# A change to a kernel

A Trainium2 kernel in Tile for eight cores. Each change is traced through the code before it is run; then its result is given, and at the end why.

## The inputs

From the reference program:

~~~python
D_MODEL = 2048
BATCH = 1
SEQ = 512
DEPTH = 1
HEAD_DIM = 64
ATT_WIDTH = 1024
RWKV_WIDTH = 1024
MIX_WIDTH = ATT_WIDTH + RWKV_WIDTH
N_ATT_HEADS = ATT_WIDTH // HEAD_DIM
N_RWKV_HEADS = RWKV_WIDTH // HEAD_DIM
DIL_PATTERNS = ((128, 1), (512, 4), (2048, 16))
ATT_BLOCK = 128
ROPE_THETA = 10000.0
DECAY_LORA = 64
AAA_LORA = 64
GATE_LORA = 160
NORM_EPS = 1e-5
LNX_EPS = 64e-5
SHIFT_WIDTH = 3 * RWKV_WIDTH + DECAY_LORA + AAA_LORA + GATE_LORA
IN_WIDTH = 4 * ATT_WIDTH + SHIFT_WIDTH + RWKV_WIDTH
kernel_name = 'hymba_rwkv7_dilated_attention_hybrid'
_first_inputs = setup_float32
_narrow_inputs = setup_float32
~~~

The reference program's inputs, by name, type and shape, before any split over the cores:

~~~text
x: bfloat16 [1, 512, 2048]
norm_g: bfloat16 [1, 2048]
w_in: bfloat16 [1, 2048, 8480]
shift_mu: bfloat16 [1, 3360]
w0: bfloat16 [1, 1024]
w2: bfloat16 [1, 64, 1024]
a0: bfloat16 [1, 1024]
a2: bfloat16 [1, 64, 1024]
g2: bfloat16 [1, 160, 1024]
k_k: bfloat16 [1, 1024]
k_a: bfloat16 [1, 1024]
r_k: bfloat16 [1, 16, 64]
lnx_g: bfloat16 [1, 1024]
lnx_b: bfloat16 [1, 1024]
w_out: bfloat16 [1, 2048, 2048]
final_g: bfloat16 [2048]
~~~

## The kernel

This version passes the check below.

~~~python
import math
import ml_dtypes
import numpy as np
import concourse.bass as bass
from concourse import mybir
BF = mybir.dt.bfloat16
F32 = mybir.dt.float32
AF = mybir.ActivationFunctionType
ALU = mybir.AluOpType
AX = mybir.AxisListType
G8 = [list(range(8))]
EIGHT = ("core_a", "core_b", "hbm")
C = 64
NCH = 8
KAPPA = 0.5 * math.exp(-0.5)
def input_shard_spec():
    return {
        "w0": (None, EIGHT),
        "w2": (None, None, EIGHT),
        "a0": (None, EIGHT),
        "a2": (None, None, EIGHT),
        "g2": (None, None, EIGHT),
        "k_k": (None, EIGHT),
        "k_a": (None, EIGHT),
        "r_k": (None, EIGHT, None),
        "lnx_g": (None, EIGHT),
        "lnx_b": (None, EIGHT),
    }
def _bf_consts():
    p = np.arange(128)
    h, s = p // 64, p % 64
    parts = {}
    parts["identc"] = 0.625 * np.eye(128)
    parts["stack"] = (s[:, None] == np.arange(64)[None, :]).astype(np.float32)
    rot = np.zeros((128, 128), np.float32)
    for m in range(128):
        if m % 64 < 32:
            rot[m + 32, m] = -1.0
        else:
            rot[m - 32, m] = 1.0
    parts["rotk"] = rot
    same = (h[:, None] == h[None, :]).astype(np.float32)
    parts["cstack"] = parts["stack"] - 1.0 / 64
    t = s
    ma = -1.0 * same * (s[:, None] < t[None, :])
    mr = same * (s[:, None] <= t[None, :])
    parts["maskar"] = np.concatenate([ma, mr], axis=1)
    for lv in range(1, 7):
        b, hb = 2**lv, 2 ** (lv - 1)
        parts[f"lm{lv}"] = (
            same
            * ((s[:, None] // b) == (t[None, :] // b))
            * ((s[:, None] // hb) % 2 == 0)
            * ((t[None, :] // hb) % 2 == 1)
        )
    rel = p[:, None] + 384 - np.arange(512)[None, :]
    n = (
        ((rel >= 0) & (rel <= 128)).astype(np.float32)
        + ((rel >= 0) & (rel % 4 == 0))
        + ((rel >= 0) & (rel % 16 == 0))
    )
    parts["abias"] = np.where(n > 0, np.log(np.maximum(n, 1.0)) / 0.625, -1e30)
    return parts
def _f32_consts():
    p = np.arange(128)
    parts = {}
    inv = 10000.0 ** (-np.arange(0, 64, 2, dtype=np.float32) / 64.0)
    ang = np.arange(512, dtype=np.float32)[None, :] * inv[p % 32][:, None]
    parts["cos"] = np.cos(ang)
    parts["sin"] = np.sin(ang)
    return parts
def _pack(parts, dt):
    off, o = {}, 0
    for k, v in parts.items():
        off[k] = (o, v.shape[1])
        o += v.shape[1]
    return np.concatenate([np.asarray(v, np.float32) for v in parts.values()], axis=1).astype(dt), off
def kernel(tc, ins, outs):
    nc = tc.nc
    x = ins["x"][0]
    W = ins["w_in"][0]
    WO = ins["w_out"][0]
    out = outs[0][0]
    cb_np, cbo = _pack(_bf_consts(), ml_dtypes.bfloat16)
    cf_np, cfo = _pack(_f32_consts(), np.float32)
    idf_d = nc.inline_tensor(np.eye(128).astype(np.float32), name="idfconst")
    pair_np = (np.arange(128)[:, None] // 2 == np.arange(128)[None, :] // 2).astype(np.float32)
    pair_d = nc.inline_tensor(pair_np, name="pairconst")
    mk_d = nc.inline_tensor(np.repeat((np.arange(8) > 0).astype(np.float32)[:, None], 128, axis=1), name="mkconst")
    id_d = nc.inline_tensor(np.eye(128).astype(ml_dtypes.bfloat16), name="idconst")
    cb_d = nc.inline_tensor(cb_np, name="cbconst")
    cf_d = nc.inline_tensor(cf_np, name="cfconst")
    from contextlib import ExitStack
    with ExitStack() as es:
        P = es.enter_context(tc.sbuf_pool(name="main", bufs=1))
        P2 = es.enter_context(tc.sbuf_pool(name="rot2", bufs=2))
        P4 = es.enter_context(tc.sbuf_pool(name="rot4", bufs=4))
        P3 = es.enter_context(tc.sbuf_pool(name="rot3", bufs=3))
        PWT = es.enter_context(tc.sbuf_pool(name="wts", bufs=3))
        PW = es.enter_context(tc.psum_pool(name="pwork", bufs=3))
        PA = es.enter_context(tc.psum_pool(name="patt", bufs=2))
        PP = es.enter_context(tc.psum_pool(name="pproj", bufs=2))
        PO = es.enter_context(tc.psum_pool(name="py", bufs=1))
        def wk(shape=(128, 512), dt=F32):
            return PW.tile(list(shape), dt, name="wk", tag="wk")
        def wa(shape=(128, 512), dt=F32):
            return PA.tile(list(shape), dt, name="wa", tag="wa")
        pid = nc.sync.partition_id()
        cb = P.tile([128, cb_np.shape[1]], BF, name="cb")
        cf = P.tile([128, cf_np.shape[1]], F32, name="cf")
        def cB(k):
            o, n = cbo[k]
            return cb[:, o : o + n]
        def cF(k):
            o, n = cfo[k]
            return cf[:, o : o + n]
        identt = P.tile([128, 128], BF, name="identt")
        ident = identt[:]
        xo = P.tile([128, 1024], BF, name="xo", tag="T1")
        xp = P.tile([16, 128], BF, name="xp")
        mk = P.tile([128, 1], F32, name="mk")
        pairs = P.tile([128, 128], F32, name="pairs")
        nc.sync.dma_start(out=xo[:], in_=x[bass.ds(pid * 64, 64), :].rearrange("t (h c) -> (t h) c", h=2))
        eps = P.tile([128, 1], F32, name="eps")
        nc.vector.memset(eps[:], 1e-5)
        ones16 = P.tile([16, 128], F32, name="ones16")
        nc.vector.memset(ones16[:], 1.0)
        rr = P.tile([128, 2], F32, name="rr")
        nc.scalar.activation(out=rr[:, 0:1], in_=eps[:], func=AF.Sqrt)
        nc.sync.dma_start(out=xp[:], in_=x[bass.ds((pid * 64 + 511) % 512, 1), :].rearrange("o (k p) -> (o k) p", p=128))
        nc.scalar.dma_start(out=ident, in_=id_d[:, :])
        nc.scalar.dma_start(out=pairs[:], in_=pair_d[:, :])
        identf = P.tile([128, 128], F32, name="identf")
        gnrow = P.tile([16, 128], BF, name="gnrow")
        vrow = P.tile([16, 128], BF, name="vrow")
        nc.scalar.dma_start(out=gnrow[:], in_=ins["norm_g"][0].rearrange("(k p) -> k p", p=128))
        nc.scalar.dma_start(out=identf[:], in_=idf_d[:, :])
        mu = ins["shift_mu"][0]
        MU_R, MU_K, MU_V, MU_L, W0_, A0_, KK_, KA_, RK_, LG_, LB_ = 0, 1, 2, 3, 6, 7, 8, 9, 10, 11, 12
        nc.sync.dma_start(
            out=vrow[0:3, :], in_=mu[0:3072].rearrange("(a n) -> a n", a=3)[:, bass.ds(pid * 128, 128)])
        nc.gpsimd.dma_start(out=vrow[3:5, :], in_=mu[3072:3328].rearrange("(a n) -> a n", a=2))
        nc.gpsimd.dma_start(out=vrow[5:6, :], in_=mu[3232:3360].rearrange("(a n) -> a n", a=1))
        for i, k_ in ((KK_, "k_k"), (W0_, "w0"), (A0_, "a0"), (KA_, "k_a"), (LG_, "lnx_g"), (LB_, "lnx_b")):
            nc.gpsimd.dma_start(out=vrow[i : i + 1, :], in_=ins[k_][:, :])
        nc.gpsimd.dma_start(out=vrow[RK_ : RK_ + 1, :], in_=ins["r_k"].rearrange("o h c -> o (h c)"))
        xrt = P.tile([128, 8 * 512 + 32], F32, name="xr")
        xres = P.tile([128, 4, 256], BF, name="xres")
        def load_w(base, n, nm, dyn=True, parts=2, after=None):
            t = PWT.tile([128, 16, n], BF, name=nm, tag="w") if dyn else P.tile([128, 16, n], BF, name=nm, tag="L")
            if after is not None:
                nc.vector.tensor_copy(out=t[0:1, 0:16:8, 0:1], in_=after)
            src = (W[:, bass.ds(pid * n + base, n)] if dyn else W[:, base : base + n]).rearrange("(k p) n -> p k n", p=128)
            st = 16 // parts
            for i in range(parts):
                nc.sync.dma_start(out=t[:, i * st : i * st + st, :], in_=src[:, i * st : i * st + st, :])
            return t
        U0 = 4096
        w_lora = load_w(U0 + 3072, 288, "w_lora", dyn=False, parts=2)
        nc.sync.dma_start(out=mk[:], in_=mk_d[bass.ds(pid, 1), :].rearrange("o p -> p o"))
        w_u_k = PWT.tile([128, 16, 128], BF, name="w_uk", tag="w")
        uk_src = W[:, bass.ds(pid * 128 + U0 + 1024, 128)].rearrange("(k p) n -> p k n", p=128)
        def load_uk(a):
            for h in range(2):
                q = 8 * h + 4 * a
                nc.sync.dma_start(out=w_u_k[:, q : q + 4, :], in_=uk_src[:, q : q + 4, :])
        load_uk(0)
        w2p = P.tile([128, 128], BF, name="w2p")
        a2p = P.tile([128, 128], BF, name="a2p")
        g2a = P.tile([128, 128], BF, name="g2a")
        g2b = P.tile([128, 128], BF, name="g2b")
        nc.gpsimd.memset(w2p[:], 0.0)
        nc.gpsimd.memset(a2p[:], 0.0)
        nc.gpsimd.memset(g2b[:], 0.0)
        nc.sync.dma_start(out=w2p[0:64, :], in_=ins["w2"][0])
        nc.sync.dma_start(out=a2p[64:128, :], in_=ins["a2"][0])
        ps_gn = wk((128, 16))
        nc.tensor.matmul(ps_gn[:], lhsT=gnrow[:], rhs=ident[0:16, 0:16], start=True, stop=True)
        gf = P.tile([128, 16], F32, name="gf")
        nc.vector.tensor_copy(out=gf[:], in_=ps_gn[:])
        mhalf = P.tile([128, 8], F32, name="mhalf")
        nc.gpsimd.memset(mhalf[:], -0.5)
        ones_f = P.tile([128, 512], BF, name="ones_f")
        nc.gpsimd.memset(ones_f[:], 1.0)
        AR = P.tile([128, NCH, 3, 128], BF, name="AR")
        Bbd = P.tile([128, NCH, 128], BF, name="Bbd")
        Kbd = P.tile([128, NCH, 128], BF, name="Kbd")
        Vbd = P.tile([128, NCH, 128], BF, name="Vbd")
        Ybd = P.tile([128, NCH, 128], BF, name="Ybd")
        kz = P.tile([128, 2, 512], BF, name="kz")
        for tt_ in (AR, Bbd, Kbd, Vbd, Ybd, kz):
            nc.vector.memset(tt_[:], 0.0)
        nc.gpsimd.tensor_copy(out=AR[:, :, 2, :], in_=ident.unsqueeze(1).to_broadcast([128, NCH, 128]))
        front = es.enter_context(ExitStack())
        front.enter_context(tc.manual_schedule(engines={mybir.EngineType.PE, mybir.EngineType.Pool, mybir.EngineType.DVE, mybir.EngineType.Activation}))
        st = P.tile([128, 513], F32, name="st")
        nc.gpsimd.memset(st[:, 0:1], 0.0)
        hsel = P.tile([128, 2], BF, name="hsel")
        nc.gpsimd.memset(hsel[:], 0.0)
        nc.gpsimd.memset(hsel[0:64, 0:1], 1.0)
        nc.gpsimd.memset(hsel[64:128, 1:2], 1.0)
        brk = P.tile([128, 128], BF, name="brk")
        nc.gpsimd.memset(brk[:], 0.0)
        nc.gpsimd.memset(brk[0:64, 0:64], 1.0)
        nc.gpsimd.memset(brk[64:128, 64:128], 1.0)
        sxj = P.tile([128, 1024], BF, name="sxj", tag="T3")
        ssx = P.tile([128, 1], F32, name="ssx")
        spx = P.tile([16, 1], F32, name="spx")
        spj = P.tile([16, 128], BF, name="spj")
        nc.scalar.activation(out=sxj[:], in_=xo[:], func=AF.Square, accum_out=ssx[:])
        nc.scalar.activation(out=spj[:], in_=xp[:], func=AF.Square, accum_out=spx[:])
        ps_s = wk((128, 2))
        nc.tensor.matmul(ps_s[:, 0:1], lhsT=pairs[:], rhs=ssx[:], start=True, stop=True)
        nc.tensor.matmul(ps_s[:, 1:2], lhsT=ones16[:], rhs=spx[:], start=True, stop=True)
        nc.scalar.activation(out=rr[:], in_=ps_s[:], func=AF.Sqrt, scale=1.0 / 2048, bias=eps[:])
        nc.vector.reciprocal(out=rr[:], in_=rr[:])
        tanhw = P.tile([16, 1], F32, name="tanhw")
        nc.scalar.activation(out=tanhw[:], in_=spx[:], func=AF.Tanh)
        ps_p = PP.tile([128, 16], F32, name="psp", tag="proj")
        nc.tensor.matmul(ps_p[:], lhsT=xp[:], rhs=ident[0:16, 0:16], start=True, stop=True)
        xs = P.tile([128, 1024], BF, name="xs", tag="T2")
        ht = P.tile([128, 16, 64], BF, name="ht")
        hl = P.tile([128, 16, 65], BF, name="hl")
        xT = P.tile([128, 4, 8, 4, 64], BF, name="xT")
        lg = P.tile([128, 8, 3, 64], BF, name="lg")
        mga = P.tile([128, 2, 8, 256], BF, name="mga")
        mgr = P.tile([128, 2, 8, 256], BF, name="mgr")
        cc = es.enter_context(tc.collective(replica_groups=G8, shared_outs=[xT[:], lg[:], mga[:], mgr[:], xrt[:]], sems=13))
        free_sems = list(cc.sems)
        def gather(dst, src):
            rv = free_sems.pop(0)
            inc = cc.remote_dma_broadcast_einops(dst, src, remote_sem=rv, repeat="R p f -> S p R f")
            cc.wait_inc(rv, inc, acquire=[dst])
        ps_t = []
        for a in range(2):
            nc.vector.tensor_scalar(out=xs[:, a * 512 : a * 512 + 512], in0=xo[:, a * 512 : a * 512 + 512], scalar1=rr[:, 0:1], scalar2=None, op0=ALU.mult)
            ps_t.append(wk((128, 4, 128), BF))
            for j in range(4):
                nc.tensor.transpose(out=ps_t[a][:, j, :], in_=xs[:, a * 512 + j * 128 : a * 512 + j * 128 + 128], identity=ident)
        for a in range(2):
            for h in range(2):
                q = 2 * h + a
                nc.vector.tensor_tensor(
                    out=ht[:, 4 * q : 4 * q + 4, :], in0=ps_t[a][:].rearrange("p k (t h) -> p k t h", h=2)[:, :, :, h],
                    in1=gf[:, 4 * q : 4 * q + 4].unsqueeze(2).to_broadcast([128, 4, 64]), op=ALU.mult)
                gather(xT[:, q].rearrange("p r k t -> p r (k t)"), ht[:, 4 * q : 4 * q + 4, :].rearrange("p k t -> p (k t)"))
            if a == 0:
                nc.vector.tensor_copy(out=w_u_k[0:1, 4:13:8, 0:1], in_=ht[0:1, 0:16:8, 0:1])
                load_uk(1)
        nc.vector.tensor_tensor(out=rr[:, 1:2], in0=rr[:, 1:2], in1=mk[:], op=ALU.mult)
        nc.vector.scalar_tensor_tensor(out=hl[:, :, 0], in0=ps_p[:], scalar=rr[:, 1:2], in1=gf[:], op0=ALU.mult, op1=ALU.mult)
        nc.vector.tensor_copy(out=hl[:, :, 1:65], in_=ht[:])
        lo = P.tile([128, 3, 64], BF, name="lo")
        psl = PP.tile([128, 3, 65], F32, name="psl", tag="proj")
        lt = P.tile([128, 3, 64], F32, name="lt")
        for b, c0 in ((0, 0), (1, 128), (2, 160)):
            for k in range(16):
                nc.tensor.matmul(psl[:, b, :], lhsT=w_lora[:, k, c0 : c0 + 128], rhs=hl[:, k, :], start=(k == 0), stop=(k == 15))
        ps_v = wk((128, 16))
        nc.tensor.matmul(ps_v[:, 0:13], lhsT=vrow[0:13, :], rhs=ident[0:13, 0:13], start=True, stop=True)
        vf = P.tile([128, 16], F32, name="vf")
        nc.scalar.activation(out=vf[:, 0:13], in_=ps_v[:, 0:13], func=AF.Copy)
        vd = P.tile([128, 16], F32, name="vd")
        nc.gpsimd.tensor_scalar(out=vd[:, 0:6], in0=vf[:, 0:6], scalar1=-1.0, scalar2=1.0, op0=ALU.mult, op1=ALU.add)
        nc.gpsimd.tensor_scalar(out=vd[:, 6:10], in0=vf[:, 6:10], scalar1=0.5, scalar2=None, op0=ALU.mult)
        nc.gpsimd.tensor_scalar(out=vd[:, 15:16], in0=vf[:, KA_ : KA_ + 1], scalar1=-0.5, scalar2=1.0, op0=ALU.mult, op1=ALU.add)
        nc.gpsimd.tensor_scalar(out=brk[:], in0=brk[:], scalar1=vf[:, RK_ : RK_ + 1], scalar2=None, op0=ALU.mult)
        def bc3(t):
            return t[:, MU_L : MU_L + 3].unsqueeze(2).to_broadcast([128, 3, 64])
        lt2 = P.tile([128, 3, 64], F32, name="lt2")
        nc.vector.tensor_tensor(out=lt[:], in0=psl[:, :, 1:65], in1=bc3(vd), op=ALU.mult)
        nc.vector.tensor_tensor(out=lt2[:], in0=psl[:, :, 0:64], in1=bc3(vf), op=ALU.mult)
        nc.vector.tensor_tensor(out=lt[:], in0=lt[:], in1=lt2[:], op=ALU.add)
        nc.scalar.activation(out=lt2[:, 1:3, :], in_=lt[:, 1:3, :], func=AF.Tanh, scale=0.5)
        nc.scalar.activation(out=lo[0:64, 0, :], in_=lt[0:64, 0, :], func=AF.Tanh)
        nc.vector.tensor_copy(out=lo[64:128, 0, :], in_=lt[64:128, 0, :])
        nc.vector.tensor_scalar(out=lo[:, 1:3, :], in0=lt2[:, 1:3, :], scalar1=0.5, scalar2=0.5, op0=ALU.mult, op1=ALU.add)
        gather(lg[:].rearrange("p r a b -> p r (a b)"), lo[:].rearrange("p a b -> p (a b)"))
        w_u_r = load_w(U0, 128, "w_ur", after=lo[0:1, 1:3, 0:1])
        w_q = load_w(0, 128, "w_q")
        nc.sync.dma_start(out=g2a[:], in_=ins["g2"][0][0:128, :])
        nc.vector.tensor_copy(out=cb[0:1, 0:1], in_=lo[0:1, 2, 0:1])
        nc.sync.dma_start(out=cb[:], in_=cb_d[:, :])
        nc.sync.dma_start(out=g2b[96:128, :], in_=ins["g2"][0][128:160, :])
        nc.vector.tensor_copy(out=cf[0:1, 0:1], in_=lo[0:1, 2, 0:1])
        nc.sync.dma_start(out=cf[:], in_=cf_d[:, :])
        w_ka = load_w(1024, 128, "w_ka")
        w_u_v = load_w(U0 + 2048, 128, "w_uv")
        w_zr = load_w(U0 + 3360, 128, "w_zr")
        w_za = load_w(3072, 128, "w_za")
        w_va = load_w(2048, 128, "w_va")
        wo = P.tile([128, 16, 256], BF, name="wo")
        nc.sync.dma_start(out=xres[:], in_=x[:, bass.ds(pid * 256, 256)].rearrange("(i p) c -> p i c", p=128))
        nc.sync.dma_start(out=wo[:], in_=WO[:, bass.ds(pid * 256, 256)].rearrange("(k p) n -> p k n", p=128))
        fg = P.tile([128, 256], BF, name="fg")
        nc.sync.dma_start(out=fg[:], in_=ins["final_g"][bass.ds(pid * 256, 256)].partition_broadcast(128))
        def spread(src, m, dst_ps):
            rex = P2.tile([128, 512], F32, name="rex", tag="f32")
            nc.vector.tensor_copy(out=rex[:].rearrange("p (a b) -> p a b", b=512 // m), in_=src.unsqueeze(2).to_broadcast([128, m, 512 // m]))
            for t in range(4):
                nc.tensor.matmul(dst_ps[:, t * 128 : (t + 1) * 128], lhsT=rex[:, t * 128 : (t + 1) * 128], rhs=identf[:], start=True, stop=True)
        ks_all = [0, 1, 2, 3, 8, 9, 10, 11, 4, 5, 6, 7, 12, 13, 14, 15]
        def proj_part(ps, w, ks):
            for k in ks:
                nc.tensor.matmul(ps[:], lhsT=w[:, k, :], rhs=xT[:, k // 4, :, k % 4, :], start=(k == 0), stop=(k == 15))
        def proj(w, ks=range(16)):
            ps = PP.tile([128, 512], F32, name="proj", tag="proj")
            proj_part(ps, w, ks)
            return ps
        fillers = []
        done = [0.0]
        def fill(ns):
            done[0] += ns
            while done[0] > 0 and fillers:
                cost, fn = fillers.pop(0)
                fn()
                done[0] -= cost
        def proj_fill(w, after, bank=None):
            box = []
            def part(q):
                if q == 0:
                    box.append((bank or PP).tile([128, 512], F32, name="proj", tag="psY" if bank else "proj"))
                proj_part(box[0], w, range(4 * q, 4 * q + 4))
                if q == 3:
                    after(box[0])
            for q in range(4):
                fillers.append((1050, lambda q=q: part(q)))
        def shifted(ps, i, nm, o=None):
            t1 = P2.tile([128, 512], F32, name="t1", tag="f32")
            o = P.tile([128, 512], BF, name=nm) if o is None else o
            nc.scalar.activation(out=t1[:], in_=ps[:], func=AF.Copy, scale=vd[:, i : i + 1])
            nc.gpsimd.tensor_copy(out=o[:, 0:1], in_=t1[:, 0:1])
            nc.vector.scalar_tensor_tensor(
                out=o[:, 1:512], in0=ps[:, 0:511], scalar=vf[:, i : i + 1], in1=t1[:, 1:512], op0=ALU.mult, op1=ALU.add)
            return o
        ps_k = proj(w_u_k, ks_all)
        k0 = shifted(ps_k, MU_K, "k0")
        def lor(b):
            return lg[:, :, b, :]
        ps_w = wk()
        nc.tensor.matmul(ps_w[:], lhsT=w2p[:], rhs=lor(0), start=True, stop=True)
        ps_a = wk()
        nc.tensor.matmul(ps_a[:], lhsT=a2p[:], rhs=lor(0), start=True, stop=True)
        thw = P2.tile([128, 512], F32, name="thw", tag="f32")
        nc.scalar.activation(out=thw[:], in_=ps_w[:], func=AF.Tanh, scale=0.5, bias=vd[:, W0_ : W0_ + 1])
        tha = P.tile([128, 512], BF, name="tha")
        nc.scalar.activation(out=tha[:], in_=ps_a[:], func=AF.Tanh, scale=0.5, bias=vd[:, A0_ : A0_ + 1])
        sq = P4.tile([128, 512], BF, name="sq", tag="b4")
        nc.scalar.activation(out=sq[:], in_=k0[:], func=AF.Square, scale=vf[:, KK_ : KK_ + 1])
        ps_ss = wk((128, 4, 2))
        for t in range(4):
            nc.tensor.matmul(ps_ss[:, t, :], lhsT=sq[:, t * 128 : (t + 1) * 128], rhs=hsel[:], start=True, stop=True)
        nc.vector.tensor_tensor_scan(out=st[:, 1:513], data0=ones_f[:], data1=thw[:], initial=0.0, op0=ALU.add, op1=ALU.add)
        rin = P.tile([128, 8], F32, name="rin")
        nc.vector.tensor_scalar(out=rin[:], in0=ps_ss[:].rearrange("p a b -> p (a b)"), scalar1=1e-24, scalar2=None, op0=ALU.max)
        nc.gpsimd.tensor_tensor(out=rin[:], in0=rin[:], in1=mhalf[:], op=ALU.pow)
        mid = st[:, 0:512].rearrange("p (c t) -> p c t", c=NCH)[:, :, 32:33]
        dd = P.tile([128, NCH, C + 1], F32, name="dd", tag="A")
        for i, j in ((0, 64), (64, 65)):
            nc.vector.tensor_tensor(
                out=dd[:, :, i:j], in0=st[:, i : i + 512].rearrange("p (c t) -> p c t", c=NCH)[:, :, 0 : j - i] if i == 0 else
                st[:, 1:513].rearrange("p (c t) -> p c t", c=NCH)[:, :, 63:64],
                in1=mid.to_broadcast([128, NCH, j - i]), op=ALU.subtract)
        def as_c(t):
            return t[:].rearrange("p (c t) -> p c t", c=NCH)
        Ea = P.tile([128, 512], BF, name="Ea")
        Er = P.tile([128, 512], BF, name="Er")
        Ek = P.tile([128, 512], BF, name="Ek")
        nc.scalar.activation(out=as_c(Ek), in_=dd[:, :, 1:65], func=AF.Exp, scale=KAPPA)
        nc.scalar.activation(out=as_c(Ea), in_=dd[:, :, 0:64], func=AF.Exp, scale=-KAPPA)
        nc.scalar.activation(out=as_c(Er), in_=dd[:, :, 1:65], func=AF.Exp, scale=-KAPPA)
        fd = P.tile([128, 7], F32, name="fd")
        ff = P.tile([128, 7], F32, name="ff")
        nc.vector.tensor_tensor(out=fd[:], in0=mid[:, 1:8, 0], in1=mid[:, 0:7, 0], op=ALU.subtract)
        nc.scalar.activation(out=ff[:], in_=fd[:], func=AF.Exp, scale=-KAPPA)
        ps_r = PP.tile([128, 512], F32, name="proj", tag="proj")
        proj_part(ps_r, w_u_r, range(16))
        ps_rb = wk()
        spread(rin[:], 8, ps_rb)
        km = P4.tile([128, 512], BF, name="km", tag="b4")
        nc.vector.tensor_scalar(out=km[:], in0=tha[:], scalar1=vd[:, KA_ : KA_ + 1], scalar2=vd[:, 15:16], op0=ALU.mult, op1=ALU.add)
        k1 = P.tile([128, 512], BF, name="k1")
        nc.vector.tensor_tensor(out=k1[:], in0=k0[:], in1=km[:], op=ALU.mult)
        av = P4.tile([128, 512], BF, name="av", tag="b4")
        nc.vector.tensor_scalar(out=av[:], in0=tha[:], scalar1=0.5, scalar2=0.5, op0=ALU.mult, op1=ALU.add)
        def bdmul(dst, a, b):
            for h in range(2):
                s_ = slice(h * 64, h * 64 + 64)
                nc.vector.tensor_tensor(
                    out=dst(h), in0=a[s_, :].rearrange("p (c t) -> p c t", c=NCH),
                    in1=b[s_, :].rearrange("p (c t) -> p c t", c=NCH), op=ALU.mult)
        bdmul(lambda h: Kbd[h * 64 : h * 64 + 64, :, h * 64 : h * 64 + 64], k1, Ek)
        r0 = shifted(ps_r, MU_R, "r0")
        bdmul(lambda h: AR[h * 64 : h * 64 + 64, :, 1, h * 64 : h * 64 + 64], r0, Er)
        kkn = P4.tile([128, 512], BF, name="kkn", tag="b4")
        nc.vector.scalar_tensor_tensor(out=kkn[:], in0=k0[:], scalar=vf[:, KK_ : KK_ + 1], in1=ps_rb[:], op0=ALU.mult, op1=ALU.mult)
        bv_ = P4.tile([128, 512], BF, name="bv_", tag="b4")
        nc.vector.tensor_tensor(out=bv_[:], in0=kkn[:], in1=av[:], op=ALU.mult)
        bdmul(lambda h: Bbd[h * 64 : h * 64 + 64, :, h * 64 : h * 64 + 64], bv_, Ek)
        bdmul(lambda h: AR[h * 64 : h * 64 + 64, :, 0, h * 64 : h * 64 + 64], kkn, Ea)
        ps_q = proj(w_q)
        front.close()
        mixr = P.tile([128, 512], BF, name="mixr")
        mixa = P.tile([128, 512], BF, name="mixa")
        def silu2(ps, nm):
            thz = P3.tile([128, 512], F32, name="thz", tag="f32a")
            nc.scalar.activation(out=thz[:], in_=ps[:], func=AF.Tanh, scale=0.5)
            zz = P.tile([128, 512], BF, name=nm)
            nc.vector.scalar_tensor_tensor(out=zz[:], in0=thz[:], scalar=1.0, in1=ps[:], op0=ALU.add, op1=ALU.mult)
            return zz
        gz = P.tile([128, 512], BF, name="gz")
        bo = P.tile([128, 512], BF, name="bo")
        box = {}
        def after_zr(ps):
            box["zz"] = silu2(ps, "zz")
        def gate():
            ps_g = wa()
            nc.tensor.matmul(ps_g[:], lhsT=g2a[:], rhs=lor(1), start=True, stop=False)
            nc.tensor.matmul(ps_g[:], lhsT=g2b[:], rhs=lor(2), start=False, stop=True)
            nc.vector.scalar_tensor_tensor(out=gz[:], in0=box["zz"][:], scalar=0.5, in1=ps_g[:], op0=ALU.mult, op1=ALU.mult)
        def bonus():
            rk = P4.tile([128, 512], BF, name="rk", tag="b4")
            nc.gpsimd.tensor_tensor(out=rk[:], in0=r0[:], in1=k1[:], op=ALU.mult)
            ps_b = wa()
            nc.tensor.matmul(ps_b[:], lhsT=brk[:], rhs=rk[:], start=True, stop=True)
            nc.vector.tensor_tensor(out=bo[:], in0=ps_b[:], in1=v0[:], op=ALU.mult)
            nc.scalar.activation(out=bo[:], in_=bo[:], func=AF.Identity, bias=vf[:, LB_ : LB_ + 1])
        srs = [None, None]
        def ynorm_a(g):
            ysq = P2.tile([128, 4, 64], F32, name="ysq")
            nc.scalar.activation(out=ysq[:], in_=psY[g], func=AF.Square)
            rsd = P2.tile([128, 4], F32, name="rsd")
            nc.vector.tensor_reduce(out=rsd[:], in_=ysq[:], axis=AX.X, op=ALU.add)
            nc.vector.tensor_scalar(out=rsd[:], in0=rsd[:], scalar1=1.0 / 64, scalar2=64e-5, op0=ALU.mult, op1=ALU.add)
            nc.gpsimd.tensor_tensor(out=rsd[:], in0=rsd[:], in1=mhalf[:, 0:4], op=ALU.pow)
            gs = slice(4 * g, 4 * g + 4)
            nc.vector.tensor_copy(out=Ybd[0:64, gs, 0:64], in_=psY[g][0:64])
            nc.scalar.activation(out=Ybd[64:128, gs, 64:128], in_=psY[g][64:128], func=AF.Copy)
            srs[g] = P2.tile([128, 4, 64], BF, name="sr")
            nc.vector.tensor_tensor(
                out=srs[g][:], in0=cB("stack").unsqueeze(1).to_broadcast([128, 4, 64]), in1=rsd[:].unsqueeze(2).to_broadcast([128, 4, 64]), op=ALU.mult)
        def ynorm_b(g):
            ps = wk((128, 4, 64))
            for j in range(4):
                nc.tensor.matmul(ps[:, j, :], lhsT=Ybd[:, 4 * g + j, :], rhs=srs[g][:, j, :], start=True, stop=True)
            tt_ = P2.tile([128, 256], BF, name="yt")
            sl = slice(256 * g, 256 * g + 256)
            nc.vector.scalar_tensor_tensor(
                out=tt_[:], in0=ps[:].rearrange("p a b -> p (a b)"), scalar=vf[:, LG_ : LG_ + 1], in1=bo[:, sl], op0=ALU.mult, op1=ALU.add)
            nc.vector.tensor_tensor(out=mixr[:, sl], in0=tt_[:], in1=gz[:, sl], op=ALU.mult)
            gather(mgr[:, g], mixr[:, sl])
        qT = P.tile([128, 512], BF, name="qT")
        va = P.tile([128, 4, 128], BF, name="va")
        def rope_a(ps, sc):
            raw = P2.tile([128, 512], BF, name="raw")
            nc.scalar.activation(out=raw[:], in_=ps[:], func=AF.Copy, scale=sc)
            box["raw"] = raw
        def rope_b(writes):
            raw = box["raw"]
            pr = wa()
            nc.tensor.matmul(pr[:], lhsT=cB("rotk"), rhs=raw[:], start=True, stop=True)
            m1 = P3.tile([128, 512], F32, name="m1", tag="f32a")
            nc.gpsimd.tensor_tensor(out=m1[:], in0=raw[:], in1=cF("cos"), op=ALU.mult)
            m2 = P3.tile([128, 512], F32, name="m2", tag="f32a")
            nc.vector.tensor_tensor(out=m2[:], in0=pr[:], in1=cF("sin"), op=ALU.mult)
            for dst, s_ in writes:
                (nc.gpsimd if len(writes) == 1 else nc.vector).tensor_tensor(out=dst, in0=m1[s_, :], in1=m2[s_, :], op=ALU.add)
        def after_va(ps):
            raw = P2.tile([128, 512], BF, name="raw")
            nc.scalar.activation(out=raw[:], in_=ps[:], func=AF.Copy)
            ps_va = wa((128, 4, 128), BF)
            for t in range(4):
                nc.tensor.transpose(out=ps_va[:, t, :], in_=raw[:, t * 128 : t * 128 + 128], identity=ident)
            nc.scalar.activation(out=va[:], in_=ps_va[:], func=AF.Copy)
        def after_za(ps):
            box["zza"] = silu2(ps, "zza")
        PT = []
        def qk(i, h):
            if not PT:
                PTT = P.tile([128, 2, 4, 512], BF, name="PTT", tag="L")
                PT.extend([PTT[:, 0], PTT[:, 1]])
            n = 128 * (i + 1)
            ps = wa()
            nc.tensor.matmul(ps[:, 0:n], lhsT=qT[:, i * 128 : (i + 1) * 128], rhs=kz[:, h, 0:n], start=True, stop=False)
            nc.tensor.matmul(ps[:, 0:n], lhsT=cB("identc"), rhs=cB("abias")[:, 384 - 128 * i : 512], start=False, stop=True)
            nm = P4.tile([128, 1], F32, name="nm")
            nc.vector.tensor_reduce(out=nm[:], in_=ps[:, 0:n], axis=AX.X, op=ALU.max, negate=True)
            pn = P4.tile([128, 512], BF, name="pn")
            den = P4.tile([128, 1], F32, name="den")
            nc.scalar.activation(out=pn[:, 0:n], in_=ps[:, 0:n], func=AF.Exp, bias=nm[:], accum_out=den[:])
            rden = P4.tile([128, 1], F32, name="rden")
            nc.vector.reciprocal(out=rden[:], in_=den[:])
            dg = P4.tile([128, 128], BF, name="dg")
            nc.vector.tensor_scalar(out=dg[:], in0=ident, scalar1=rden[:], scalar2=None, op0=ALU.mult)
            box["at", i, h] = pn, dg
        def tr(i, h):
            n = 128 * (i + 1)
            pn, dg = box["at", i, h]
            ps2 = wa()
            for j in range(i + 1):
                nc.tensor.matmul(ps2[:, j * 128 : (j + 1) * 128], lhsT=pn[:, j * 128 : (j + 1) * 128], rhs=dg[:], start=True, stop=True)
            dst, src = PT[h][:, 0 : i + 1, i * 128 : (i + 1) * 128], ps2[:, 0:n].rearrange("p (j q) -> p j q", j=i + 1)
            nc.scalar.activation(out=dst, in_=src, func=AF.Copy)
        def pv(g):
            q0 = 256 * g
            ps_o = wa((128, 256))
            for h in range(2):
                for j in range(2 * g + 2):
                    c0 = max(q0, j * 128)
                    nc.tensor.matmul(
                        ps_o[h * 64 : h * 64 + 64, c0 - q0 : 256], lhsT=va[:, j, h * 64 : h * 64 + 64], rhs=PT[h][:, j, c0 : q0 + 256],
                        start=(j == 0), stop=(j == 2 * g + 1))
            nc.vector.scalar_tensor_tensor(
                out=mixa[:, q0 : q0 + 256], in0=ps_o[:], scalar=0.5, in1=box["zza"][:, q0 : q0 + 256], op0=ALU.mult, op1=ALU.mult)
            gather(mga[:, g], mixa[:, q0 : q0 + 256])
        def out_r(t):
            g, i = t // 2, t % 2
            pso = box["pso", t] = PP.tile([128, 256], F32, name="pso", tag="proj") if t < 2 else wk((128, 256))
            nc.tensor.matmul(pso[:], lhsT=ident, rhs=xres[:, t, :], start=True, stop=False)
            for R in range(8):
                nc.tensor.matmul(pso[:], lhsT=mgr[:, g, R, i * 128 : i * 128 + 128], rhs=wo[:, 8 + R, :], start=False, stop=False)
        def out_a(t):
            g, i = t // 2, t % 2
            pso = box["pso", t]
            for R in range(8):
                nc.tensor.matmul(pso[:], lhsT=mga[:, g, R, i * 128 : i * 128 + 128], rhs=wo[:, R, :], start=False, stop=(R == 7))
        def out_tile(t):
            g, i = t // 2, t % 2
            pso = box["pso", t]
            ob = P2.tile([128, 129], F32, name="ob")
            jk = P2.tile([128, 256], BF, name="jk")
            nc.scalar.activation(out=jk[:], in_=pso[:], func=AF.Square, accum_out=ob[:, 128:129])
            nc.vector.tensor_tensor(out=ob[:, 0:128].bitcast(BF), in0=pso[:], in1=fg[:], op=ALU.mult)
            og = xrt[:, t * 1032 : t * 1032 + 1032].rearrange("p (r f) -> p r f", r=8)
            gather(og, ob[:])
        def out_fin(t):
            i = t % 2
            og = xrt[:, t * 1032 : t * 1032 + 1032].rearrange("p (r f) -> p r f", r=8)
            rf = P2.tile([128, 1], F32, name="rf")
            nc.vector.tensor_reduce(out=rf[:], in_=og[:, :, 128:129].rearrange("p r j -> p j r"), axis=AX.X, op=ALU.add)
            nc.vector.tensor_scalar(out=rf[:], in0=rf[:], scalar1=1.0 / 2048, scalar2=1e-5, op0=ALU.mult, op1=ALU.add)
            nc.gpsimd.tensor_tensor(out=rf[:], in0=rf[:], in1=mhalf[:, 0:1], op=ALU.pow)
            oj = og[:, :, 0:128].bitcast(BF)
            nc.vector.tensor_scalar(out=oj, in0=oj, scalar1=rf[:], scalar2=None, op0=ALU.mult)
            (nc.sync if i == 0 else nc.scalar).dma_start(out=out[t * 128 : t * 128 + 128, :].rearrange("p (r c) -> p r c", r=8), in_=oj)
        v0 = P.tile([128, 512], BF, name="v0")
        def after_uv(ps):
            shifted(ps, MU_V, "v0", v0)
            for h in range(2):
                s_ = slice(h * 64, h * 64 + 64)
                nc.gpsimd.tensor_copy(out=Vbd[s_, :, h * 64 : h * 64 + 64], in_=v0[s_, :].rearrange("p (c t) -> p c t", c=NCH))
        gates = [(512, gate), (262, bonus)]
        rope_a(ps_q, 0.125)
        rope_b([(qT[:], slice(0, 128))])
        proj_fill(w_ka, lambda ps: rope_a(ps, 1.0))
        fillers.append((262, lambda: rope_b([(kz[0:64, 0, :], slice(0, 64)), (kz[64:128, 1, :], slice(64, 128))])))
        proj_fill(w_u_v, after_uv, PO)
        early, fillers = fillers, []
        proj_fill(w_zr, after_zr)
        zr_parts, fillers = fillers, []
        order = [(i, h) for i in (1, 0, 3, 2) for h in range(2)]
        att = []
        for u in range(len(order) + 2):
            if u < len(order):
                att.append((131 * (order[u][0] + 1), lambda u=u: qk(*order[u])))
            if u >= 2:
                att.append((66 * (order[u - 2][0] + 1), lambda u=u: tr(*order[u - 2])))
        proj_fill(w_za, after_za)
        proj_fill(w_va, after_va)
        va_za, fillers = fillers, []
        fillers = zr_parts
        LT = P.tile([128, NCH, 5, 128], BF, name="LT")
        identb = ident.unsqueeze(1).to_broadcast([128, 4, 128])
        maskb = cB("maskar").unsqueeze(1).to_broadcast([128, 2, 256])
        def chunk_mats(c2, src, o, act):
            ps = wk((128, 2, 256))
            for j in range(2):
                nc.tensor.matmul(ps[:, j, :], lhsT=src[:, c2 + j, :], rhs=AR[:, c2 + j, 0:2, :].rearrange("p a b -> p (a b)"), start=True, stop=True)
            if act:
                raw = P2.tile([128, 2, 256], BF, name="ltr")
                nc.scalar.activation(out=raw[:], in_=ps[:], func=AF.Copy)
                ps = raw
            nc.vector.tensor_tensor(out=LT[:, c2 : c2 + 2, o : o + 2, :].rearrange("p c a b -> p c (a b)"), in0=ps[:], in1=maskb, op=ALU.mult)
        def masked(lv, g, eng, nm):
            al = P2.tile([128, 4, 128], BF, name=nm)
            eng.tensor_tensor(out=al[:], in0=LT[:, 4 * g : 4 * g + 4, 0, :], in1=cB(f"lm{lv}").unsqueeze(1).to_broadcast([128, 4, 128]), op=ALU.mult)
            return al
        Al = {}
        T = [None, None]
        TT = [None, None]
        def inv_init(g):
            al = masked(1, g, nc.vector, f"Xp{g}")
            TT[g] = P2.tile([128, 4, 128], BF, name=f"TT{g}")
            nc.vector.tensor_tensor(out=TT[g][:], in0=al[:], in1=identb, op=ALU.add)
            Al[1, g] = masked(2, g, nc.vector if g == 0 else nc.gpsimd, f"al{g}")
            ps = wk((128, 4, 128))
            for j in range(4):
                nc.tensor.matmul(ps[:, j, :], lhsT=TT[g][:, j, :], rhs=ident, start=True, stop=True)
            T[g] = P2.tile([128, 4, 128], BF, name=f"T{g}")
            nc.scalar.activation(out=T[g][:], in_=ps[:], func=AF.Copy)
        Xs = [None, None]
        def inv_x(lv, g):
            ps = wk((128, 4, 128))
            for j in range(4):
                nc.tensor.matmul(ps[:, j, :], lhsT=Al[lv, g][:, j, :], rhs=T[g][:, j, :], start=True, stop=True)
            Xs[g] = P2.tile([128, 4, 128], BF, name=f"Xp{g}")
            nc.vector.tensor_tensor(out=Xs[g][:], in0=ps[:], in1=identb, op=ALU.add)
            if lv < 5:
                Al[lv + 1, g] = masked(lv + 2, g, nc.vector if g == 0 else nc.gpsimd, f"al{g}")
        def inv_t(lv, g):
            if lv < 5:
                ps3 = wk((128, 4, 128))
                for j in range(4):
                    nc.tensor.matmul(ps3[:, j, :], lhsT=TT[g][:, j, :], rhs=Xs[g][:, j, :], start=True, stop=True)
                Tn = P2.tile([128, 4, 128], BF, name=f"T{g}")
                nc.scalar.activation(out=Tn[:], in_=ps3[:], func=AF.Copy)
                T[g] = Tn
            ps2 = wk((128, 4, 128))
            for j in range(4):
                nc.tensor.matmul(ps2[:, j, :], lhsT=Xs[g][:, j, :], rhs=TT[g][:, j, :], start=True, stop=True)
            TTn = P2.tile([128, 4, 128], BF, name=f"TT{g}")
            (nc.scalar.activation(out=TTn[:], in_=ps2[:], func=AF.Copy) if g == 0 else nc.vector.tensor_copy(out=TTn[:], in_=ps2[:]))
            TT[g] = TTn
        Anat = P.tile([128, NCH, 128], BF, name="Anat", tag="T1")
        Knat = P.tile([128, NCH, 128], BF, name="Knat", tag="T2")
        def natural(src, dst, sc, g):
            ps = wk((128, 4, 128), BF)
            for j in range(4):
                nc.tensor.transpose(out=ps[:, j, :], in_=src(4 * g + j), identity=ident)
            nc.scalar.activation(out=dst, in_=ps[:], func=AF.Copy, scale=sc)
        def nat_a(g):
            natural(lambda c: AR[:, c, 0, :], Anat[:, 4 * g : 4 * g + 4], -1.0, g)
        def nat_b(g):
            natural(lambda c: Bbd[:, c, :], LT[:, 4 * g : 4 * g + 4, 4, :], 1.0, g)
        def nat_k(g):
            natural(lambda c: Kbd[:, c, :], Knat[:, 4 * g : 4 * g + 4], 1.0, g)
        chunk_mats(0, Bbd, 0, False)
        chunk_mats(2, Bbd, 0, True)
        nat_a(0)
        chunk_mats(4, Bbd, 0, False)
        chunk_mats(6, Bbd, 0, True)
        inv_init(0)
        nat_b(0)
        inv_init(1)
        Vs = P.tile([128, NCH, 64], BF, name="Vs")
        W1 = P.tile([128, NCH, 64], BF, name="W1")
        def next_early(lv):
            for _ in range(2):
                if early:
                    early.pop(0)[1]()
                elif fillers:
                    fillers.pop(0)[1]()
                    break
            if lv >= 4:
                for _ in range(2 if lv == 5 else 1):
                    att.pop(0)[1]()
        for lv in range(1, 6):
            inv_x(lv, 0)
            if lv == 1:
                chunk_mats(0, Kbd, 2, False)
            elif lv == 2:
                chunk_mats(4, Kbd, 2, False)
            elif lv == 4:
                nat_a(1)
            next_early(lv)
            inv_x(lv, 1)
            inv_t(lv, 0)
            if lv == 1:
                chunk_mats(2, Kbd, 2, False)
            elif lv == 2:
                chunk_mats(6, Kbd, 2, False)
            elif lv == 4:
                nat_k(0)
            elif lv == 5:
                ps = wk((128, NCH, 64))
                for c in range(NCH):
                    nc.tensor.matmul(ps[:, c, :], lhsT=Vbd[:, c, :], rhs=cB("cstack"), start=True, stop=True)
                nc.scalar.activation(out=Vs[:], in_=ps[:], func=AF.Copy)
            next_early(lv)
            inv_t(lv, 1)
        ps = wk((128, NCH, 64))
        for c in range(NCH):
            nc.tensor.matmul(ps[:, c, :], lhsT=LT[:, c, 2, :], rhs=Vs[:, c, :], start=True, stop=True)
        nc.scalar.activation(out=W1[:], in_=ps[:], func=AF.Copy)
        while fillers:
            fillers.pop(0)[1]()
        gate()
        bonus()
        nat_b(1)
        nat_k(1)
        U0s = P.tile([128, NCH, 64], BF, name="U0s")
        Pbd = P.tile([128, NCH, 128], BF, name="Pbd", tag="T3")
        MG = P.tile([128, NCH, 2, 128], BF, name="MG", tag="A")
        S = P.tile([128, NCH, 64], BF, name="S")
        psYt = PO.tile([128, NCH, 64], F32, name="psY", tag="psY")
        psY = [psYt[:, 0:4], psYt[:, 4:8]]
        def pu(g):
            gs = slice(4 * g, 4 * g + 4)
            ps = wk((128, 4, 128))
            for j in range(4):
                nc.tensor.matmul(ps[:, j, :], lhsT=TT[g][:, j, :], rhs=Anat[:, 4 * g + j, :], start=True, stop=True)
            nc.scalar.activation(out=Pbd[:, gs], in_=ps[:], func=AF.Copy)
            ps = wk((128, 4, 64))
            for j in range(4):
                nc.tensor.matmul(ps[:, j, :], lhsT=TT[g][:, j, :], rhs=W1[:, 4 * g + j, :], start=True, stop=True)
            nc.scalar.activation(out=U0s[:, gs], in_=ps[:], func=AF.Copy)
        def mg(c2):
            ps = wk((128, 2, 256))
            for j in range(2):
                nc.tensor.matmul(
                    ps[:, j, :].rearrange("p (a b) -> p a b", a=2), lhsT=Pbd[:, c2 + j, :], rhs=LT[:, c2 + j, 1:5:3, :],
                    start=(j == 0 or c2 % 4 == 0), stop=(c2 % 4 == 0))
            mo, ar = MG[:, c2 : c2 + 2].rearrange("p c a b -> p c (a b)"), AR[:, c2 : c2 + 2, 1:3, :].rearrange("p c a b -> p c (a b)")
            if c2 % 4 == 2:
                nc.tensor.matmul(ps[:], lhsT=ident, rhs=ar, start=False, stop=True)
                nc.scalar.activation(out=mo, in_=ps[:], func=AF.Copy)
            else:
                nc.vector.tensor_tensor(out=mo, in0=ps[:], in1=ar, op=ALU.add)
        def chain(c):
            psc = wk((128, 64))
            nc.tensor.matmul(psc[:], lhsT=LT[:, c, 4, :], rhs=U0s[:, c, :], start=True, stop=False)
            nc.tensor.matmul(psc[:], lhsT=Knat[:, c, :], rhs=Vs[:, c, :], start=False, stop=(c == 0))
            if c > 0:
                nc.tensor.matmul(psc[:], lhsT=MG[:, c, 1, :], rhs=S[:, c, :], start=False, stop=True)
            nc.vector.tensor_scalar(out=S[:, c + 1, :], in0=psc[:], scalar1=ff[:, c : c + 1], scalar2=None, op0=ALU.mult)
        def yout(c):
            py = psY[c // 4][:, c % 4, :]
            nc.tensor.matmul(py, lhsT=LT[:, c, 1, :], rhs=U0s[:, c, :], start=True, stop=False)
            nc.tensor.matmul(py, lhsT=LT[:, c, 3, :], rhs=Vs[:, c, :], start=False, stop=(c == 0))
            if c > 0:
                nc.tensor.matmul(py, lhsT=MG[:, c, 0, :], rhs=S[:, c, :], start=False, stop=True)
        pu(0)
        pu(1)
        mg(0)
        mg(2)
        chain(0)
        mg(4)
        yout(0)
        chain(1)
        mg(6)
        yout(1)
        for c in range(2, 7):
            chain(c)
            yout(c)
            if c == 3:
                ynorm_a(0)
            elif c == 5:
                ynorm_b(0)
        yout(7)
        ynorm_a(1)
        ynorm_b(1)
        for _, fn in att[:4] + va_za[:2] + att[4:6] + va_za[2:4] + att[6:8] + va_za[4:6] + att[8:9] + va_za[6:] + att[9:] + [(0, lambda: pv(0))]:
            fn()
        with tc.manual_schedule(engines={mybir.EngineType.PE}):
            out_r(0)
            pv(1)
            out_r(1)
            out_a(0)
            out_a(1)
            out_r(2)
            out_a(2)
            out_r(3)
            out_a(3)
        for t in range(4):
            out_tile(t)
        for t in range(4):
            out_fin(t)
~~~

## The check

Each version is built for the chip and then run in the instruction-level simulator with its race detector on. The run must end, and the outputs must be finite and agree with the reference within bounds. A version can fail by a data race, a semaphore race, a deadlock, NaN or inf, wrong values, a read of memory that it has not written, or a refusal by the build. The simulator fills memory that was never written with NaN and refuses most reads of bytes that still belong to an earlier tile. Tile gives a tile its slot at its first write; tiles of one tag take their slots in the order in which the code first writes them, while other ready work may be reordered; a deadlock over slots is found when the kernel is built. The race detector takes semaphore waits and drains, with what follows from them, as order. Queue order serves between TensorE's matmuls and transposes, except in the row-tile case below; on another engine it does not order a compute instruction's write after an earlier compute instruction's read, whatever the distance. It also counts as data races, when nothing orders them, two engines on one PSUM bank and 32-partition quadrant, reads included; two matmuls from different row tiles of one tiling mode into one bank and quadrant; and two Pool instructions in which different Q7 cores both read or both write the same 16 partitions, the cores being counted from each operand's start partition. A wait on an engine's compute instruction covers its earlier compute instructions. Most reads of SBUF or PSUM bytes last written under another tensor's name are refused, padding included.

## Change 1, to the kernel above

~~~diff
--- before.py
+++ after.py
@@ -341,6 +341,9 @@
         nc.tensor.matmul(ps_w[:], lhsT=w2p[:], rhs=lor(0), start=True, stop=True)
         ps_a = wk()
         nc.tensor.matmul(ps_a[:], lhsT=a2p[:], rhs=lor(0), start=True, stop=True)
+        warm = wa()
+        for k in range(4):
+            nc.tensor.matmul(warm[:], lhsT=w_u_k[:, k, :], rhs=xT[:, 0, :, k, :], start=True, stop=True)
         thw = P2.tile([128, 512], F32, name="thw", tag="f32")
         nc.scalar.activation(out=thw[:], in_=ps_w[:], func=AF.Tanh, scale=0.5, bias=vd[:, W0_ : W0_ + 1])
         tha = P.tile([128, 512], BF, name="tha")
@@ -630,17 +633,14 @@
             nc.scalar.activation(out=dst, in_=ps[:], func=AF.Copy, scale=sc)
         def nat_a(g):
             natural(lambda c: AR[:, c, 0, :], Anat[:, 4 * g : 4 * g + 4], -1.0, g)
-        def nat_b(g):
-            natural(lambda c: Bbd[:, c, :], LT[:, 4 * g : 4 * g + 4, 4, :], 1.0, g)
-        def nat_k(g):
-            natural(lambda c: Kbd[:, c, :], Knat[:, 4 * g : 4 * g + 4], 1.0, g)
+        nc.sync.dma_start_transpose(out=LT[:, :, 4, :], in_=Bbd[:].rearrange("p c t -> p (c t)"))
+        nc.sync.dma_start_transpose(out=Knat[:], in_=Kbd[:].rearrange("p c t -> p (c t)"))
         chunk_mats(0, Bbd, 0, False)
         chunk_mats(2, Bbd, 0, True)
         nat_a(0)
         chunk_mats(4, Bbd, 0, False)
         chunk_mats(6, Bbd, 0, True)
         inv_init(0)
-        nat_b(0)
         inv_init(1)
         Vs = P.tile([128, NCH, 64], BF, name="Vs")
         W1 = P.tile([128, NCH, 64], BF, name="W1")
@@ -669,8 +669,6 @@
                 chunk_mats(2, Kbd, 2, False)
             elif lv == 2:
                 chunk_mats(6, Kbd, 2, False)
-            elif lv == 4:
-                nat_k(0)
             elif lv == 5:
                 ps = wk((128, NCH, 64))
                 for c in range(NCH):
@@ -686,8 +684,6 @@
             fillers.pop(0)[1]()
         gate()
         bonus()
-        nat_b(1)
-        nat_k(1)
         U0s = P.tile([128, NCH, 64], BF, name="U0s")
         Pbd = P.tile([128, NCH, 128], BF, name="Pbd", tag="T3")
         MG = P.tile([128, NCH, 2, 128], BF, name="MG", tag="A")
~~~

### Trace

1. The diff, hunk by hunk.
 - Hunk 1: adds `warm = wa()`, one `[128, 512]` F32 tile of tag `wa` (pool `PA`, two slots), and four TensorE matmuls into it from `w_u_k[:, k, :]` and `xT[:, 0, :, k, :]`, k = 0..3.
 - Hunk 2: deletes `nat_b` and `nat_k`, adds two `nc.sync.dma_start_transpose` calls (`Bbd` to `LT[:, :, 4, :]`, `Kbd` to `Knat`), and drops `nat_b(0)`.
 - Hunk 3: drops the `lv == 4` branch holding `nat_k(0)`.
 - Hunk 4: drops `nat_b(1)` and `nat_k(1)`.

2. Warm operands. At k = 0, `lhsT` is `[128, 128]` BF and `rhs` is `xT[:, 0, :, 0, :]`, `[128, 8, 64]`, so 512 columns and 2048 bytes of fp32 output: one full bank. The middle trips k = 1, 2 and the last, k = 3, change only the index. `w_u_k[:, 0:4]` comes from `load_uk(0)`, where h = 0 and a = 0 give q = 0 and load `w_u_k[:, 0:4, :]`. The later `tensor_copy` into `w_u_k[0:1, 4:13:8, 0:1]` touches k = 4 and 12 only. `xT[:, 0]` is filled by the first gather, q = 2·0 + 0 = 0, closed by `cc.wait_inc(rv, inc, acquire=[dst])`. Every operand byte has a writer before the read.

3. Does the warm tile collide with anything in PSUM? The pools hold 3 + 2 + 2 + 1 = 8 banks, and `warm` takes a slot in `PA` that already exists. The four matmuls are on TensorE with full 128-row operands, so there is a single row tile and queue order serves between them. Each has `start=True`, so it clears and overwrites, and nothing reads the result. The next `wa` tiles are first written by TensorE (`rope_b`, `gate`, `bonus`, `qk`), after `warm` is released. No engine other than TensorE touches the bank in between.

4. Could `warm` hold up the manually ordered front? `wa()` has no earlier user, so a slot is free. In PE order the matmuls stand after `ps_a`, which needs `lg`, and after `proj(w_u_k, ks_all)`, which has already needed all of `xT` and `w_u_k`. Nothing new is waited on. `w_u_k` is freed six matmuls later (`ps_w`, `ps_a` and the four warm ones), which delays `w_ka`; PE does not wait for `w_ka` before these matmuls.

5. Legality of the transposing DMAs. They are issued on `nc.sync`, an HWDGE queue; the dtype is bf16; the destination is SBUF; partitions number 128, a multiple of 16. The Trainium skill's DMA page requires those plus 32-byte alignment. `LT` has 5·128·2 = 1280 bytes per chunk, and slot 4 starts at 1024 within each; both are multiples of 32. `Knat` is dense, with 256 bytes per chunk. The source `Bbd[:].rearrange("p c t -> p (c t)")` is `[128, 1024]`, contiguous. Neither operand steps partitions outside dim 0. No accumulate or cast is combined. The builder's treatment of a three-dimensional `out` is not printed; 1024 × 128 transposed elements match 128 · 8 · 128.

6. Are the values the same? The removed code gave `LT[p, c, 4, q] = Bbd[q, c, p]` with scale 1.0, and likewise `Knat[p, c, q] = Kbd[q, c, p]`. The transpose of `[128, (c t)]` has rows `c·128 + t`; placed in `[128, c, 128]` with the row block as the middle dim, row `c·128 + p` goes to partition p, block c. For c = 0, p = 5, q = 9 that is `Bbd[9, 0, 5]`; for c = 7 the rows are 896..1023, giving `Bbd[q, 7, p]`. Both equal the old results; the sign −1.0 belongs to `nat_a`, which stays. A transposed copy of bf16 is exact, as it was through PSUM.

7. Are the sources complete and under their own names? The `memset` over `Bbd` and `Kbd` writes the off-diagonal blocks, and the two `bdmul` calls write the diagonal halves on VectorE, all eight chunks at once. Both are traced before the DMAs, so Tile adds the read-after-write waits. Nothing writes either tensor afterwards, so no write-after-read remains; `chunk_mats` only reads.

8. Are the destinations clean? `chunk_mats` writes `LT` slots 0..1 (o = 0) and 2..3 (o = 2), disjoint from slot 4. `Knat` has tag `T2`, whose only earlier tile is `xs`. `xs` was last read by the eight transposes into `ps_t`, long before `bdmul` fills `Kbd`. Tile releases `xs` after those reads, and the DMA is now the first writer of `Knat`. `Anat` has `T1` and is unaffected.

9. Are all consumers ordered after the DMAs? `mg` reads `LT[:, c2 + j, 1:5:3, :]`, slots 1 and 4, for c2 = 0, 2, 4, 6; `chain(c)` reads `LT[:, c, 4, :]` and `Knat[:, c, :]` for c = 0..6. All are traced after the DMAs, which wrote all of 0..7. The removed calls carried their own tile waits only, and no name `nat_b` or `nat_k` is left.

10. Can the sync queue close a cycle? Traced before the transposes are loads that wait for slots of tag `w` (three): `w_za` waits for `w_ka` and `w_va` for `w_u_v`. If they precede the transposes on the queue, the transposes wait for the `w_ka` and `w_u_v` projections. Those parts are in `early`, run in the inverse loop; they need `xT`, weights and PSUM slots, none of which needs slot 4 or `Knat`. `w_zr` waits for `w_q`, read in the front. The `wk` tiles in the loop are evacuated without the DMAs. There is no cycle.

11. Transposes beside remote traffic. The Trainium skill's hang-debugging page warns of a DMA hang when transposes overlap remote writes that close a cycle. The `xT` and `lg` gathers precede `Bbd` and `Kbd` by data (`tha` and `thw` come from `lg`), and Tile serializes transposes against remote-DMA sends. The `mgr` gather needs `chain`, hence the transposes; `mga` is traced later, so its send waits too. A faster peer may still write into this core during its transposes, but the stated cycles need a transposing core that also sends meanwhile, which the serialization excludes. Both transposes are on SP, one stream, so the two-stream corruption does not arise.

12. Rotation of `wk`. Four tiles drop out, each allocated and fully evacuated in its own call; the remaining ones still rotate through three slots with tracked waits. The semaphore count is unchanged: 4 + 1 + 2 + 2 + 4 = 13 gathers.

13. Weighing. No fault was found. The riskiest new access is the transposing DMA into the strided `LT[:, :, 4, :]`; it closes on the disjoint slots of `chunk_mats` and the tracked reads in `mg` and `chain`. What remains is the unprinted handling of the 3-D output and of an SBUF source by the builder, and the handling of arriving remote writes. The forecast is a pass.

Verdict before the run: it passes the check (chance of passing: 75 in 100).

### Result

The version failed with a data race.

~~~text
   bass_rust.RaceCondition: Serialization hazard on a cycle of SEngines: remote DMAs cross links from each SEngine to the next, all can be in flight at once, and on at least one SEngine one of them (A) ends, writing SBUF while a crossbar transpose of its destination core can be in flight, and the next (B) starts while a transpose of its sender can. Only the links on the cycle are listed, as kind (chip's routing id, SEngine)>(chip's routing id, SEngine).
   core 3 > core 0: I-1066 (complete once core 0's semaphore $106 >= 4) over Rmtv (0, 3)>(0, 2); A: transpose I-508 (complete once core 0's semaphore $126 >= 64)
   core 0 > core 2: I-244 (complete once core 2's semaphore $101 >= 8) over Rmtv (0, 2)>(0, 3); B: transpose I-508 (complete once core 0's semaphore $126 >= 64)
~~~

## Why change 1 failed

Another version passed the same check. Against the failing version (the hunks that bear on the fault; 3 others are left out):

~~~diff
--- before.py
+++ after.py
@@ -633,14 +635,17 @@
             nc.scalar.activation(out=dst, in_=ps[:], func=AF.Copy, scale=sc)
         def nat_a(g):
             natural(lambda c: AR[:, c, 0, :], Anat[:, 4 * g : 4 * g + 4], -1.0, g)
-        nc.sync.dma_start_transpose(out=LT[:, :, 4, :], in_=Bbd[:].rearrange("p c t -> p (c t)"))
-        nc.sync.dma_start_transpose(out=Knat[:], in_=Kbd[:].rearrange("p c t -> p (c t)"))
+        def nat_b(g):
+            natural(lambda c: Bbd[:, c, :], LT[:, 4 * g : 4 * g + 4, 4, :], 1.0, g)
+        def nat_k(g):
+            natural(lambda c: Kbd[:, c, :], Knat[:, 4 * g : 4 * g + 4], 1.0, g)
         chunk_mats(0, Bbd, 0, False)
         chunk_mats(2, Bbd, 0, True)
         nat_a(0)
         chunk_mats(4, Bbd, 0, False)
         chunk_mats(6, Bbd, 0, True)
         inv_init(0)
+        nat_b(0)
         inv_init(1)
         Vs = P.tile([128, NCH, 64], BF, name="Vs")
         W1 = P.tile([128, NCH, 64], BF, name="W1")
@@ -669,6 +674,8 @@
                 chunk_mats(2, Kbd, 2, False)
             elif lv == 2:
                 chunk_mats(6, Kbd, 2, False)
+            elif lv == 4:
+                nat_k(0)
             elif lv == 5:
                 ps = wk((128, NCH, 64))
                 for c in range(NCH):
@@ -684,6 +691,8 @@
             fillers.pop(0)[1]()
         gate()
         bonus()
+        nat_b(1)
+        nat_k(1)
         U0s = P.tile([128, NCH, 64], BF, name="U0s")
         Pbd = P.tile([128, NCH, 128], BF, name="Pbd", tag="T3")
         MG = P.tile([128, NCH, 2, 128], BF, name="MG", tag="A")
~~~

The rule is the skill's § X-Bar Transpose ‖ Remote Writes condition for a cycle of SEngines, which the message applies. Core 0's `dma_start_transpose` (I-508) is on both ends.

B is core 0's I-244 to core 2, likely the first `gather(xT[:, q]...)`. `Bbd` and `Kbd` depend on `xT` and `lg` as received by core 0. That says nothing about core 0's copy reaching core 2, which only core 2's semaphore $101 counts. `cc.wait_inc` itself executes nothing here and concerns only the arrivals on this core.

A is I-1066 from core 3, likely `gather(mgr[:, 0]...)`: the five gathers before it are four of `xT` and one of `lg`, matching $106 against $101. Core 3 reaches it on its own data plus delivered `xT` and `lg`. It needs nothing of core 0's transposes and nothing of core 2's copy. So both writes and I-508 can overlap, and the routes (0, 3)>(0, 2) and (0, 2)>(0, 3) close the cycle.

The repair deletes both DMA transposes and restores `nat_b` and `nat_k` on TensorE with ScalarE evacuation. That cures it: no crossbar transpose remains.

A chip is at risk: the skill calls the outcome a hard DMA hang, measured for transposes beside two-way traffic. It labels the cycle condition a working model. This kernel was not run there.

The trace in hindsight. Step 11 asked the right question and closed it wrongly: "the stated cycles need a transposing core that also sends meanwhile, which the serialization excludes". It took "Tile serializes transposes against remote-DMA sends" to mean that every earlier send has landed at every peer before a transpose starts. It also used "The `xT` and `lg` gathers precede `Bbd` and `Kbd` by data", which holds only for inbound copies.

The printed code shows the gap. `gather` gives `wait_inc` an `acquire=[dst]`, the local destination, and no line makes core 0 learn that core 2 received its copy. The step even conceded that a faster peer's write may arrive during the transposes, so the outbound half was all that held the cycle open.

Step 7's and step 9's dependencies are right but are local to one core. Step 13 ranked the strided `LT` write as riskiest; the remote traffic was.

To carry over. When a crossbar DMA transpose is added to a kernel with remote broadcasts, check both directions on each core: own sends still undelivered to peers, and faster peers' later sends arriving. Having received the peers' data does not show that this core's own sends have landed, unless the peers had waited for those sends before they sent that data.
